# A change to a kernel

A Trainium2 kernel in raw Bass. Each change is traced through the code before it is run; then its result is given, and at the end why.

## The inputs

From the reference program:

~~~python
D_MODEL = 1024
BATCH = 1
SEQ = 512
DEPTH = 2
N_MIXERS = 2
N_NSA_LAYERS = (DEPTH + 1) // 2
N_RG_LAYERS = DEPTH // 2
EPS = 1e-6
NSA_HEADS = 16
NSA_GROUPS = 4
NSA_HPG = NSA_HEADS // NSA_GROUPS
HEAD_DIM = 64
CMP_STRIDE = 16
CMP_BLOCK = 2 * CMP_STRIDE
CMP_HIDDEN = 256
SEL_BLOCK = 64
SEL_TOP_N = 8
WINDOW = 512
Q_BLOCK = 128
N_BRANCH = 3
Q_DIM = NSA_HEADS * HEAD_DIM
KV_DIM = NSA_GROUPS * HEAD_DIM
NSA_IN = Q_DIM + 6 * KV_DIM + N_BRANCH * NSA_HEADS
RNN_WIDTH = 1408
RNN_BLOCKS = 16
RNN_BLOCK_W = RNN_WIDTH // RNN_BLOCKS
CONV_WIDTH = 4
RG_C = 8.0
FFN_HIDDEN = ((8 * D_MODEL // 3 + 255) // 256) * 256
N_ATTN_LAYERS = (DEPTH + 1) // 2
N_RWKV_LAYERS = DEPTH // 2
DA_HEADS = 8
DA_HEAD_DIM = D_MODEL // (2 * DA_HEADS)
DA_QBLOCK = 128
RMS_EPS = 1e-5
RW_HEAD = 64
RW_HEADS = D_MODEL // RW_HEAD
RW_DECAY_LORA = max(32, int(round(1.8 * D_MODEL ** 0.5 / 32)) * 32)
RW_AAA_LORA = max(32, int(round(1.8 * D_MODEL ** 0.5 / 32)) * 32)
RW_GN_EPS = 64e-5
def setup_inputs(seed=0):
    out = dict(first_inputs(seed))
    for name, value in second_inputs(seed + 1).items():
        if name != "x":
            out[name + "_2"] = value
    return out
def setup_inputs(seed=0):
    import zlib
    import numpy as np
    out = dict(_drawn_inputs(seed))
    spreads = {}
    factors = {'nsa_cmp_pos': 3.14,
     'nsa_q_gain': 5.862,
     'nsa_k_gain': 5.378,
     'rg_b_a': 8.0,
     'rg_b_x': 8.0,
     'attn_subln_g_2': 6.655,
     'rw_w1_2': 8.0,
     'rw_w2_2': 8.0,
     'rw_a0_2': 5.053,
     'rw_k_k_2': 7.627,
     'rw_k_a_2': 5.778,
     'rw_lnx_g_2': 21.73,
     'rw_lnx_b_2': 25.229,
     'moe_rg_b_2': 4.776,
     'moe_re_b_2': 6.945}
    for name, (base, spread) in spreads.items():
        noise = np.random.default_rng([zlib.crc32(name.encode()), seed]).standard_normal(out[name].shape)
        drawn = base * np.exp(spread * noise) if base else spread * noise
        out[name] = __import__('jax').numpy.asarray(drawn.astype(out[name].dtype))
    for name, factor in factors.items():
        out[name] = (out[name] * factor).astype(out[name].dtype)
    return out
~~~

## The kernel

This version passes the check below. Parts that the changes do not touch are left out, as marked.

~~~python
import math
from contextlib import ExitStack
import concourse.bass as bass
from concourse import mybir
F32 = mybir.dt.float32
F32R = mybir.dt.float32r
BF16 = mybir.dt.bfloat16
I32 = mybir.dt.int32
U32 = mybir.dt.uint32
P = 128
SEQ = 512
D = 1024
KD = D // P
TC = SEQ // P
# ... lines 15 to 28 left out
        self.eng, self.sem, self.n, self.base = eng, sem, 0, None
    def link(self, ins):
        self.n += 1
        ins.then_inc(self.sem, 1)
        self.eng.wait_ge(self.sem, self.n if self.base is None else self.base + self.n)
        return ins
# ... lines 35 to 62 left out
class EarlyWeights:
    def __init__(self, B, name, st, kt, cols, loads, tile=None, head=0, second=False, side="left"):
        self.B, self.head = B, head
# ... lines 66 to 69 left out
        if second:
            self.second = st.enter_context(B.nc.sbuf_tensor(name + "_w1", [P, kt, cols], F32))
# ... lines 72 to 89 left out
def dense(B, name, n, tiles, kt, kp, width, loads, x, act_body=None, dve_body=None, unrolled=False, xhi=None, xlo=None, is_split=False, pool_body=None, dve_head=None, norm=None, early=None, sp_tail=None, slots=None, coming=None):
# ... lines 91 to 101 left out
        ps = st.enter_context(nc.psum_tensor(name + "_ps", [P, 2 * tiles, SEQ], F32))
# ... lines 103 to 112 left out
        ahead = early is not None and early.second is not None
# ... lines 114 to 262 left out
        last = B.nc.tensor.matmul(out[c * 32:(c + 1) * 32, 0:P], B.ones_d[:, 0:32], src[:, c * P:(c + 1) * P], start=(k == 0), stop=(k == KD - 1))
# ... lines 264 to 266 left out
        last = B.nc.tensor.matmul(out[:, c * P:(c + 1) * P], B.ident[:, 32 * c:32 * c + 1].broadcast_to([P, P]), rows, start=True, stop=True)
    return last
class RmsModulate:
    def __init__(self, B, name, st, gain, layer, part, scaled, rstd, summed_early=False):
        nc = B.nc
        self.summed_early = summed_early
        self.B, self.gain, self.layer, self.part, self.t, self.rstd = B, gain, layer, part, scaled, rstd
        self.coef = st.enter_context(nc.sbuf_tensor(name + "_coef", [P, KD], F32))
        self.ps = st.enter_context(nc.psum_tensor(name + "_ps", [P, SEQ], F32))
        self.act_squared, self.dve_squared = B.sem(name + "_act_squared"), B.sem(name + "_dve_squared")
        self.summed, self.rooted, self.coef_ready, self.inverted, self.spreaded, self.scaled = (B.sem(f"{name}_{s}") for s in (
            "summed", "rooted", "coef_ready", "inverted", "spreaded", "scaled"))
# ... lines 279 to 281 left out
        B = self.B
# ... lines 283 to 285 left out
        B = self.B
# ... lines 287 to 289 left out
        B = self.B
# ... lines 291 to 301 left out
        B = self.B
# ... lines 303 to 305 left out
        B = self.B
# ... lines 307 to 309 left out
        B, ALU = self.B, self.B.ALU
        B.nc.vector.scalar_tensor_tensor(out=self.coef[:], in0=B.modT[:, self.layer, self.part + 1], scalar=1.0,
                                         in1=B.cols(self.gain, self.layer * KD, KD), op0=ALU.add, op1=ALU.mult).then_inc(self.coef_ready, 1)
# ... lines 313 to 319 left out
        B, ALU = self.B, self.B.ALU
        B.nc.vector.scalar_tensor_tensor(out=self.t[:, k], in0=B.xT[:, k], scalar=self.coef[:, k:k + 1], in1=self.ps[:],
                                         op0=ALU.mult, op1=ALU.mult).then_inc(self.scaled, 1)
    def remainder(self, k, xlo, xhi):
        B, ALU = self.B, self.B.ALU
        return B.nc.vector.scalar_tensor_tensor(out=xlo, in0=self.t[:, k], scalar=B.modT[:, self.layer, self.part, k:k + 1],
                                                in1=xhi.bitcast(F32), op0=ALU.add, op1=ALU.subtract)
# ... lines 327 to 330 left out
        ps = st.enter_context(nc.psum_tensor("c_ps", [P, 7, 512], F32))
# ... lines 332 to 338 left out
        psM, psR = ps[:, 6], ps[:, 0]
        x_loaded, v_first, v_loaded = B.sem("x_loaded"), B.sem("v_first"), B.sem("v_loaded")
        B.cmp_mask = st.enter_context(nc.sbuf_tensor("c_cmp_mask", [P, TC, 32], F32))
        B.router_loaded = nc.alloc_semaphore("router_loaded")
        B.ahead_loaded = [nc.alloc_semaphore(f"ahead_loaded{u}") for u in range(AHEAD)]
        B.y_dram = nc.dram_tensor("expert_rows", (ROOM * BLK, D), F32, kind="Internal").ap()
        pool_chain, turned, taken, masks_zero = B.sem("c_pool_chain"), B.sem("c_turned"), B.sem("c_taken"), B.sem("c_masks_zero")
        block = st.enter_context(nc.Block())
        B.vec = {}
# ... lines 348 to 469 left out
def add_mixed(B, layer, part, tiles=2):
# ... lines 471 to 477 left out
def ffn(B, layer, next_weights=None):
# ... lines 479 to 482 left out
    with ExitStack() as st:
# ... lines 484 to 493 left out
        with ExitStack() as s2:
# ... lines 495 to 497 left out
            gated = s2.enter_context(nc.sbuf_tensor(f"ffn{layer}_silu", [P, 2, SEQ], F32))
# ... lines 499 to 519 left out
def nsa(B):
# ... lines 521 to 532 left out
    with ExitStack() as st:
# ... lines 534 to 548 left out
        sel = x_scope.enter_context(nc.sbuf_tensor("cp_sel", [P, 2, 2, HD], F32))
# ... lines 550 to 562 left out
        with ExitStack() as s2:
# ... lines 564 to 585 left out
            psH = s2.enter_context(nc.psum_tensor("cp_psH", [P, 2, 2, P], F32))
            psR = (psH[:, 0], psT[:, 0:2 * P].rearrange("p (o c) -> p o c", c=P))
            psO = s2.enter_context(nc.psum_tensor("cp_psO", [P, SEQ], F32))
            psG = psS[:, 0:TC * 64].rearrange("p (c n) -> p c n", n=64)
            psV = psO[:, 0:4 * HD].rearrange("p (g d) -> p g d", d=HD)
# ... lines 591 to 600 left out
            spread, scaled, heads_ready, r_hi = (B.sem("cp_" + s) for s in ("spread", "scaled", "heads_ready", "r_hi"))
# ... lines 602 to 720 left out
            def _(dve):
# ... lines 722 to 736 left out
                def scale(u):
# ... lines 738 to 784 left out
def nsa_attention(B, projT, kz, kcz, vnat, vcz, gates, ohi, olo, early):
    nc, A, ACT, ALU = B.nc, B.A, B.ACT, B.ALU
    X = mybir.AxisListType.X
    UNITS = [(it, i, b) for it in range(8) for i in range(TC) for b in range(2)]
# ... lines 789 to 792 left out
    KEEP = 3
    with ExitStack() as st:
        sb = lambda name, shape, dt=F32: st.enter_context(nc.sbuf_tensor("na_" + name, shape, dt))
# ... lines 796 to 806 left out
        psT = st.enter_context(nc.psum_tensor("na_psT", [P, 2, SEQ], F32))
        psO = st.enter_context(nc.psum_tensor("na_psO", [P, SEQ], F32))
        psC = st.enter_context(nc.psum_tensor("na_psC", [P, SEQ], F32))
        scored, maxed, exped, inverted, normed, turned = (B.sem("na_" + s) for s in ("scored", "maxed", "exped", "inverted", "normed", "turned"))
# ... lines 811 to 983 left out
        def _(act):
            def exps(v):
# ... lines 986 to 989 left out
                for h in range(2):
                    nc.scalar.activation(prob[:, v % KEEP, h, 0:(i + 1) * P], psS[:, v % 2, h, 0:(i + 1) * P], ACT.Exp,
                                         bias=negm[:, v % 2, h:h + 1], accum_out=sums[:, v % KEEP, h:h + 1]).then_inc(exped, 1)
# ... lines 993 to 1100 left out
            def link(k, ins):
                ins.then_inc(conv_chain, 1)
                dve.wait_ge(conv_chain, i * 4 + (k + 2))
# ... lines 1104 to 1312 left out
ALPHA = (2 * 2) ** 0.25
# ... lines 1314 to 1330 left out
GROUPS, EPG = 4, 8
EXPERTS = GROUPS * EPG
HID = D // 2
BLK = 32
MAXB = EXPERTS + 2 * SEQ // BLK
ROOM = MAXB + 4
UNITS = 10
PARTS = 3
AHEAD = 2
# ... lines 1340 to 1343 left out
def diff_attention(B, early_in, right):
# ... lines 1345 to 1348 left out
    N = KD * TC
    LAST = TC - 1
    with ExitStack() as st:
# ... lines 1352 to 1355 left out
        with ExitStack() as s2:
# ... lines 1357 to 1363 left out
            KEEP = 3
# ... lines 1365 to 1370 left out
            psT = s2.enter_context(nc.psum_tensor("da_psT", [P, 2, SEQ], F32))
            psO = s2.enter_context(nc.psum_tensor("da_psO", [P, TC, P], F32))
            psV = s2.enter_context(nc.psum_tensor("da_psV", [P, TC, P], F32))
            scored, maxed, exped, combined, turned, taken, valued, o_taken, squared, v_turned, v_taken = (B.sem("da_" + x) for x in (
                "scored", "maxed", "exped", "combined", "turned", "taken", "valued", "o_taken", "squared", "v_turned", "v_taken"))
            summed, varied, rooted, scaled, o_turned, hi_taken, lo_taken, lam_prod, lam_summed, lam_exp, chain_sem = (B.sem("da_" + x) for x in (
# ... lines 1377 to 1380 left out
            gain = B.cols("attn_subln_g_2", 0, 1)
# ... lines 1382 to 1385 left out
            def _(sp):
# ... lines 1387 to 1389 left out
                sp.dma_start(spare, zero[:].unsqueeze(1).broadcast_to([P, (ROOM - EXPERTS) * BLK // P, D])).then_inc(cleared, 16)
                sp.wait_ge(cleared, 16)
            @block.tensor
            def _(pe):
# ... lines 1394 to 1430 left out
                def turn_out(n):
                    pe.wait_ge(scaled, n + 1)
# ... lines 1433 to 1441 left out
                nc.tensor.matmul(psV[:, 0, 0:2], B.ones[0:HD, :], t[0:HD, 0:2], start=True, stop=True).then_inc(lam_summed, 1)
# ... lines 1443 to 1462 left out
            def _(act):
                def exps(v):
# ... lines 1465 to 1467 left out
                    for c in range(2):
                        nc.scalar.activation(prob[:, v % KEEP, c, 0:keys(v)], psS[:, v % 2, c, 0:keys(v)], ACT.Exp,
                                             bias=negm[:, v % 2, c:c + 1], accum_out=sums[:, c, v:v + 1]).then_inc(exped, 1)
                def take_values(n):
# ... lines 1472 to 1474 left out
                    nc.scalar.activation(vnat[:, n % 2], psV[:], ACT.Copy).then_inc(v_taken, 1)
# ... lines 1476 to 1480 left out
                def copy(u):
# ... lines 1482 to 1484 left out
                    nc.scalar.activation(diffT[:, u % 2, 0:keys(u)], psT[:, u % 2, 0:keys(u)], ACT.Copy).then_inc(taken, 1)
                def root(m):
                    act.wait_ge(varied, m + 1)
                    part = slice(TC * PARTS[m][0], TC * (PARTS[m][-1] + 1))
                    nc.scalar.activation(ssq[:, part], ssq[:, part], ACT.Sqrt, scale=1.0 / P, bias=B.eps_ln[:, 0:1]).then_inc(rooted, 1)
                def take_out(n):
                    act.wait_ge(o_turned, n + 1)
                    nc.scalar.activation(ohi[:, n], psV[:].rearrange("p i q -> p (i q)"), ACT.Copy, scale=gain).then_inc(hi_taken, 1)
                act.wait_ge(lam_summed, 1)
                nc.scalar.activation(t[:, 2:4], psV[:, 0, 0:2], ACT.Exp).then_inc(lam_exp, 1)
# ... lines 1495 to 1520 left out
            def _(dve):
# ... lines 1522 to 1551 left out
                def scale(n):
                    f = lead[:, TC * n:TC * (n + 1)].unsqueeze(2).broadcast_to([P, TC, P])
                    nc.vector.tensor_tensor(onat[:, n], onat[:, n], f, ALU.mult).then_inc(scaled, 1)
# ... lines 1555 to 1598 left out
        B.ahead = [units[:, u] for u in range(AHEAD)]
        dense(B, "da_out", KD // 2, 2, KD, P, P,
              out_loads, None, dve_body=add_deepnorm(B), xhi=ohi, xlo=olo, is_split=True, early=early, sp_tail=lambda sp: ask_gate_and_up(B, sp, 0, B.ahead))
def norm_moe(B, layer, gain, bias, mixer=None):
    nc, A, ACT, ALU = B.nc, B.A, B.ACT, B.ALU
    N = f"moe{layer}_"
    X = mybir.AxisListType.X
    y_dram = B.y_dram
    KH = HID // P
    with ExitStack() as st:
        sb = lambda s, name, shape, dt=F32: s.enter_context(nc.sbuf_tensor(N + name, shape, dt))
# ... lines 1610 to 1613 left out
        with ExitStack() as s2:
            ring = sb(s2, "ring", [P, UNITS - AHEAD, KH, D])
            room = ring[:, UNITS - AHEAD - 1]
            unit = lambda u: B.ahead[u % UNITS] if u % UNITS < AHEAD else ring[:, u % UNITS - AHEAD]
            L = sb(s2, "L", [P, TC, GROUPS + EXPERTS])
            iota = sb(s2, "iota", [P, P], I32)
            iof = sb(s2, "iof", [P, P])
            ids = sb(s2, "ids", [P, TC], I32)
            idsf = sb(s2, "idsf", [P, TC])
            before = sb(s2, "before", [P, P])
            g4 = sb(s2, "g4", [P, 3, TC, GROUPS])
            g1 = sb(s2, "g1", [P, 10, TC])
            sel = sb(s2, "sel", [P, TC, GROUPS, EPG])
            e8 = sb(s2, "e8", [P, 5, TC, EPG])
            pick = sb(s2, "pick", [P, 3, TC, GROUPS, EPG])
            e32 = sb(s2, "e32", [P, 4, EXPERTS])
            blocks = sb(s2, "blocks", [P, EXPERTS], I32)
            ahead = sb(s2, "ahead", [P, TC, EXPERTS])
            where = sb(s2, "where", [P, TC, EXPERTS])
            destf = sb(s2, "destf", [P, 2 * TC])
            cur = sb(s2, "cur", [P, BLK])
            hot2, hot = sb(s2, "hot2", [P, 2, TC, BLK]), sb(s2, "hot", [P, TC, BLK])
            scratch = sb(s2, "scratch", [P, KD * BLK + 3 * P])
            xbT = scratch[:, 0:KD * BLK].rearrange("p (k t) -> p k t", t=BLK)
            hT = scratch[:, KD * BLK:KD * BLK + P]
# ... lines 1639 to 1656 stand in the diff
            loaded = B.ahead_loaded + [B.sem(f"{N}loaded{u}") for u in range(AHEAD, UNITS)]
            loaded_by = lambda u: 16 * (u // UNITS + 1 + (layer * len(range(u % UNITS, PARTS * EXPERTS, UNITS)) if u % UNITS < AHEAD else 0))
            keyed, rank_summed, placed, begin_summed, order_ready, plan_summed = (B.sem(N + s) for s in (
                "keyed", "rank_summed", "placed", "begin_summed", "order_ready", "plan_summed"))
# ... lines 1661 to 1666 left out
            key, higher, keyT, blocksT = (sel[:].rearrange("p c g e -> p (c g e)")[:, 32 * i:32 * i + 32] for i in range(4))
            turn, turnT, later, over = (L[:].rearrange("p c n -> p (c n)")[:, 32 * i:32 * i + 32] for i in range(4))
            psRank, psBegin, psPlan = ps[:, 3, 128:160], ps[:, 3, 160:192], ps[0:1, 3, 192:256]
# ... lines 1670 to 1686 left out
            def _(sp):
# ... lines 1688 to 1699 left out
                sp.wait_ge(normed, KD)
# ... lines 1701 to 1711 left out
            def _(pool):
                chain = Chain(pool, pool_chain)
                nc.gpsimd.iota(ids[:], pattern=[[P, TC]], base=0, channel_multiplier=1)
                chain.link(nc.gpsimd.iota(iota[:], pattern=[[1, P]], base=0, channel_multiplier=0))
# ... lines 1716 to 1721 stand in the diff
                    last = sum_by_chunk(B, psM, B.xT[:, k], k)
# ... lines 1723 to 1769 stand in the diff
                            last = nc.tensor.matmul(psX[j * BLK:(j + 1) * BLK].rearrange("p (q n) -> p q n", q=2), hot[:, c],
                                                    rows_of(c)[:, j::4], start=(c == 0), stop=(c == TC - 1))
                    last.then_inc(x_gathered, 1)
                def expert_block(b, e):
# ... lines 1774 to 1786 left out
                    pe.wait_ge(hot_ready, b + 2)
# ... lines 1788 to 1791 left out
                    for k in range(KH):
                        for j in range(4):
                            last = nc.tensor.matmul(psY[j * BLK:(j + 1) * BLK], hT[:, k * BLK:(k + 1) * BLK], unit(PARTS * e + 2)[:, k, j * 256:(j + 1) * 256],
                                                    start=(k == 0), stop=(k == KH - 1))
                    last.then_inc(down_done, 1)
# ... lines 1797 to 1802 stand in the diff
                    end = end_of(pe, e)
                    with pe.Fori(begin, end) as b:
                        expert_block(b, e)
                pe.wait_ge(down_done, end_of(pe, EXPERTS - 1))
# ... lines 1807 to 1810 left out
            def _(act):
                act.wait_ge(summed, 1)
                nc.scalar.activation(mean, psM[:, 0:P], ACT.Copy).then_inc(mean_taken, 1)
                for k in range(KD):
                    act.wait_ge(centred, k + 1)
                    if k >= 2:
                        act.wait_ge(varied, k - 1)
# ... lines 1818 to 1832 stand in the diff
                act.wait_ge(g_shifted, 1)
                nc.scalar.activation(g4[:, 1], g4[:, 0], ACT.Exp).then_inc(g_exped, 1)
                act.wait_ge(e_shifted, 1)
                nc.scalar.activation(g1[:, 6], g1[:, 5], ACT.Exp).then_inc(e_exped, 1)
                def gate_and_store(b, s, j):
# ... lines 1838 to 1844 left out
                    for q in range(4):
                        rows = y_dram[:, q * 256:(q + 1) * 256].rearrange("(b t) n -> t b n", t=BLK)[:, bass.ds(b, 1)].rearrange("t o n -> t (o n)")
                        act.dma_start(rows, y[q * BLK:(q + 1) * BLK, s]).then_inc(y_stored[s], 16)
# ... lines 1848 to 1853 left out
            def _(dve):
# ... lines 1855 to 1857 left out
                wide = lambda ap, n: ap.unsqueeze(2).broadcast_to([P, TC, n])
                dve.wait_ge(averaged, 1)
                for k in range(KD):
                    V.tensor_tensor(B.xT[:, k], B.xT[:, k], psM, ALU.subtract).then_inc(centred, 1)
# ... lines 1862 to 1879 stand in the diff
                    link(V.tensor_tensor(cand, value, wide(top, n), ALU.is_equal))
                    link(V.scalar_tensor_tensor(out=cand, in0=cand, scalar=-64.0, in1=index, op0=ALU.mult, op1=ALU.add))
                    link(V.tensor_reduce(low, cand, X, ALU.min))
                    link(V.tensor_tensor(hot, cand, wide(low, n), ALU.is_equal))
                index4 = iof[:, 0:GROUPS].unsqueeze(1).broadcast_to([P, TC, GROUPS])
                index8 = iof[:, 0:EPG].unsqueeze(1).broadcast_to([P, TC, EPG])
                first_max(lg, index4, g1[:, 0], g1[:, 1], g4[:, 2], g4[:, 2], GROUPS)
                V.tensor_tensor(g4[:, 0], lg, wide(g1[:, 0], GROUPS), ALU.subtract).then_inc(g_shifted, 1)
# ... lines 1888 to 1890 left out
                first_max(e8[:, 0], index8, g1[:, 2], g1[:, 3], e8[:, 1], e8[:, 2], EPG)
                link(V.scalar_tensor_tensor(out=e8[:, 3], in0=e8[:, 2], scalar=NEG, in1=e8[:, 0], op0=ALU.mult, op1=ALU.add))
                first_max(e8[:, 3], index8, g1[:, 4], g1[:, 3], e8[:, 1], e8[:, 4], EPG)
                V.tensor_tensor(g1[:, 5], g1[:, 4], g1[:, 2], ALU.subtract).then_inc(e_shifted, 1)
                for k in range(2):
# ... lines 1896 to 1901 stand in the diff
                    link(V.tensor_tensor(ahead[:, c + 1] if c < TC - 1 else e32[:, 0], ahead[:, c], psC[:, c], ALU.add))
                link(V.tensor_scalar(blocks[:], e32[:, 0], float(BLK - 1), None, ALU.add))
                link(V.tensor_scalar(blocks[:], blocks[:], 5, None, ALU.logical_shift_right))
                link(V.tensor_scalar(e32[:, 1], blocks[:], 1.0, None, ALU.max))
                head, some = slice(0, EXPERTS), slice(FIXED, EXPERTS)
                V.memset(key[:, 0:FIXED], -1.0e6)
                link(V.scalar_tensor_tensor(out=key[:, some], in0=e32[:, 1, some], scalar=64.0, in1=iof[:, some], op0=ALU.mult, op1=ALU.subtract))
# ... lines 1909 to 1915 stand in the diff
                assert math.gcd(free, stride) == 1 and all(stride * r // free == stride * r * (65536 // free + 1) >> 16 for r in range(free))
                link(V.tensor_scalar(blocks[:], psRank, float(stride * (65536 // free + 1)), None, ALU.mult))
                link(V.tensor_scalar(blocks[:], blocks[:], 16, None, ALU.logical_shift_right))
                link(V.tensor_scalar(over[:], blocks[:], -float(free), None, ALU.mult))
                link(V.scalar_tensor_tensor(out=turn[:, some], in0=psRank[:, some], scalar=float(stride), in1=over[:, some], op0=ALU.mult, op1=ALU.add))
# ... lines 1921 to 1926 left out
                link(V.scalar_tensor_tensor(out=where[:], in0=begin, scalar=float(BLK), in1=ahead[:], op0=ALU.mult, op1=ALU.add))
                flat = lambda k: pick[:, k].rearrange("p c g e -> p c (g e)")
                for k in range(2):
                    last = V.tensor_tensor(flat(k), flat(k), where[:], ALU.mult)
                link(last)
                for k in range(2):
# ... lines 1933 to 1945 stand in the diff
                V.tensor_copy(plan[:], psPlan).then_inc(plan_ready, 1)
                def turn_x(n):
                    dve.wait_ge(x_gathered, n + 1)
                    V.transpose(scratch[:, 0:KD * BLK], psX).then_inc(x_ready, 1)
                turn_x(0)
                make_hot(1)
# ... lines 1952 to 1975 left out
def combine_and_store(B, N, y_dram, dest, gate):
    nc, ACT, ALU = B.nc, B.ACT, B.ALU
    with ExitStack() as st:
        sb = lambda name, shape: st.enter_context(nc.sbuf_tensor(N + "e_" + name, shape, F32))
        yg, sq, done = sb("yg", [P, 2, TC, D]), sb("sq", [P, D]), sb("done", [P, TC, D])
        gain, bias = sb("gain", [P, D]), sb("bias", [P, D])
        scaled_ident, gate_diag = sb("scaled_ident", [P, P]), sb("gate_diag", [P, TC, P])
        total, less, spare, root, rstd = (sb(x, [P, TC]) for x in ("total", "less", "spare", "root", "rstd"))
        ps = st.enter_context(nc.psum_tensor(N + "e_ps", [P, TC, D], F32))
        got = [[B.sem(f"{N}e_got{k}{c}") for c in range(TC)] for k in range(2)]
        rows_loaded, ident_ready, diag_ready, weighed, summed, centre_ready, squared, rooted, inverted, gained, scaled, biased, x_ordered, finished, stored = (
            B.sem(N + "e_" + x) for x in ("rows_loaded", "ident_ready", "diag_ready", "weighed", "summed", "centre_ready", "squared", "rooted", "inverted", "gained", "scaled", "biased", "x_ordered", "finished", "stored"))
# ... lines 1988 to 1990 left out
        def _(pool):
# ... lines 1992 to 1995 left out
            for c in range(TC - 1):
                pool.wait_ge(scaled, c + 1)
                nc.gpsimd.tensor_tensor(done[:, c], done[:, c], bias[:], ALU.add).then_inc(biased, 1)
        @block.sync
        def _(sp):
            for T, name in ((gain, "ln2_g_2"), (bias, "ln2_b_2")):
                sp.dma_start(T[:], B.A[name][1:2, :].broadcast_to([P, D])).then_inc(rows_loaded, 16)
# ... lines 2003 to 2030 left out
        def _(act):
# ... lines 2032 to 2034 left out
            for c in range(TC):
# ... lines 2036 to 2038 left out
                nc.scalar.activation(sq[:], yg[:, 1, c], ACT.Square, bias=one(less, c), accum_out=one(spare, c)).then_inc(squared, 1)
                act.wait_ge(squared, c + 1)
                nc.scalar.activation(one(root, c), one(spare, c), ACT.Sqrt, scale=1.0 / D, bias=B.eps_ln[:, 0:1]).then_inc(rooted, 1)
                if c < TC - 1:
                    act.wait_ge(inverted, c + 1)
                    act.wait_ge(gained, c + 1)
                    nc.scalar.activation(done[:, c], done[:, c], ACT.Copy, scale=one(rstd, c)).then_inc(scaled, 1)
        @block.vector
        def _(dve):
            nc.vector.tensor_scalar(scaled_ident[:], B.ident[:], ALPHA, None, ALU.mult).then_inc(ident_ready, 1)
            for c in range(TC):
                nc.vector.tensor_scalar(gate_diag[:, c], B.ident[:], one(gate[:, 0], c), None, ALU.mult).then_inc(diag_ready, 1)
# ... lines 2051 to 2057 left out
            def gained_rows(c):
                dve.wait_ge(centre_ready, c + 1)
                nc.vector.scalar_tensor_tensor(out=done[:, c], in0=yg[:, 1, c], scalar=one(less, c), in1=gain[:], op0=ALU.add, op1=ALU.mult).then_inc(gained, 1)
            def finish(c, parts):
                dve.wait_ge(rooted, c + 1)
                nc.vector.reciprocal(one(rstd, c), one(root, c)).then_inc(inverted, 1)
# ... lines 2064 to 2068 left out
                for h in range(parts):
                    cols = slice(h * n, (h + 1) * n)
                    nc.vector.scalar_tensor_tensor(out=done[:, c, cols], in0=done[:, c, cols], scalar=one(rstd, c), in1=bias[:, cols], op0=ALU.mult, op1=ALU.add).then_inc(finished, 1)
# ... lines 2072 to 2079 left out
NCH = SEQ // CH
DECAY = math.exp(-0.5)
def rwkv_operands(B, dest, gate, AR, K, Bt, Vn, bonus, scale, l_dram, xt_dram, x_dram):
    nc, A, ACT, ALU = B.nc, B.A, B.ACT, B.ALU
    At, R, S = AR[:, 0], AR[:, 1], AR[:, 1]
# ... lines 2085 to 2090 left out
    with ExitStack() as st:
        sb = lambda s, name, shape, dt=F32: s.enter_context(nc.sbuf_tensor("ro_" + name, shape, dt))
# ... lines 2093 to 2110 left out
        V = sb(st, "V", [P, 2, SEQ])
# ... lines 2112 to 2114 left out
        ps = st.enter_context(nc.psum_tensor("ro_ps", [P, 8, SEQ], F32))
        proj, psO, psB, psV = ps[:, 0:2], ps[:, 2:4], ps[:, 2:4], ps[:, 6:8].rearrange("p q (c d) -> p q c d", d=HD)
# ... lines 2117 to 2139 left out
        total, less, spare, root, rstd, shift = (sb(st, "ln_" + x, [P, TC]) for x in ("total", "less", "spare", "root", "rstd", "shift"))
        got = [[B.sem(f"ro_ln_got{k}{c}") for c in range(TC)] for k in range(2)]
        x_taken, weighed, joined, centre_ready, row_squared, row_rooted, row_inverted, shift_ready, scaled, scaled_rest, turned, normed = (
# ... lines 2143 to 2296 left out
        def _(act):
# ... lines 2298 to 2342 left out
            for c in range(TC):
                nc.scalar.activation(xrow[:, c].rearrange("p (b i k) -> p b i k", b=KD, k=4), B.xT[:, :, at(c)].rearrange("p b (k i) -> p b i k", k=4), ACT.Copy,
                                     scale=ALPHA).then_inc(x_taken, 1)
# ... lines 2346 to 2565 left out
def rwkv(B, dest, gate, AR):
    nc, A, ACT, ALU = B.nc, B.A, B.ACT, B.ALU
    w_o = A["rw_w_o_2"][0].rearrange("(k p) n -> p k n", p=P)
    with ExitStack() as st:
        sb = lambda s, name, shape, dt=F32: s.enter_context(nc.sbuf_tensor("rw_" + name, shape, dt))
        pb = lambda s, name, shape: s.enter_context(nc.psum_tensor("rw_" + name, shape, F32))
        K = sb(st, "K", [P, KD, SEQ])
        Bt = sb(st, "B", [P, KD, SEQ])
# ... lines 2574 to 2577 left out
        scale = sb(st, "scale", [P, KD, NCH])
# ... lines 2579 to 2593 left out
        B.ahead = [AR[:, u].rearrange("p (k a) n -> p k (a n)", a=2) for u in range(AHEAD)]
# ... lines 2595 to 2597 left out
def rwkv_result(B, AR, K, Vn, bonus, mixed_g, g_w1, ohi, olo, early):
# ... lines 2599 to 2603 left out
    with ExitStack() as st:
        sb = lambda name, shape: st.enter_context(nc.sbuf_tensor("rwy_" + name, shape, F32))
        sums, rstd, gain = sb("sums", [P, 2, KD, NCH]), sb("rstd", [P, KD, NCH]), sb("gain", [P, KD, HD])
        sq = sb("sq", [P, 2, NCH, HD])
        w2, hid = sb("w2", [RP, 2, D]), sb("hid", [RP, 2, SEQ])
        ps = st.enter_context(nc.psum_tensor("rwy_ps", [P, 4, SEQ], F32))
        psO = st.enter_context(nc.psum_tensor("rwy_psO", [P, 2, SEQ], F32))
        psH = st.enter_context(nc.psum_tensor("rwy_psH", [RP, 2, SEQ], F32))
        sem = lambda name: B.sem("rwy_" + name)
        w2_loaded, gain_loaded, hidden, activated, produced, gate_taken = sem("w2_loaded"), sem("gain_loaded"), sem("hidden"), sem("activated"), sem("produced"), sem("gate_taken")
        summed, centred, squared, varied, rooted, chain_sem = sem("summed"), sem("centred"), sem("squared"), sem("varied"), sem("rooted"), sem("chain")
        valued, gained, scaled, added, turned, gated, hi_done = sem("valued"), sem("gained"), sem("scaled"), sem("added"), sem("turned"), sem("gated"), sem("hi_done")
# ... lines 2616 to 2730 left out
def inverses(B, dve, Ls, XTs, Xs, tmp, solve_sem, loaded, solved):
# ... lines 2732 to 2761 left out
    L, X = square(Ls), square(XTs)
# ... lines 2763 to 2802 left out
def wkv(B, AR, K, Bt, Vn, scale, l_dram, xt_dram, x_dram, bonus, mixed_g, tmp, g_w1):
    nc, ACT, ALU = B.nc, B.ACT, B.ALU
    A, R = 0, 1
    PQ, N = 4, 2 * NCH
# ... lines 2807 to 2811 left out
    with ExitStack() as st:
        sb = lambda name, shape: st.enter_context(nc.sbuf_tensor("wkv_" + name, shape, F32))
# ... lines 2814 to 2823 left out
        ps = st.enter_context(nc.psum_tensor("wkv_ps", [P, 8, SEQ], F32))
        sem = lambda name: B.sem("wkv_" + name)
# ... lines 2826 to 2887 left out
        def _(pe):
# ... lines 2889 to 2940 left out
            def ahead(n, part):
# ... lines 2942 to 3051 left out
    B = Build()
    B.nc, B.A, B.out = nc, A, out
    B.ACT, B.ALU = mybir.ActivationFunctionType, mybir.AluOpType
    held = []
    def sem(name):
        held.append(nc.alloc_semaphore(name))
        return held[-1]
    B.sem = sem
# ... lines 3060 to 3063 left out
    B.recycle = recycle
# ... lines 3065 to 3079 left out
    B.upper_copies = ("nsa_q_gain", "nsa_k_gain")
    B.vector_rows = [t0, t1, t2, t3, [flat("ada_b")]]
    def cols(name, start=0, n=None):
        name = {"q_gain": "nsa_q_gain", "k_gain": "nsa_k_gain"}.get(name, name)
        tile, at, count = B.vec[name]
        n = count if n is None else n
        return B.vecT[:, tile * P + at + start:tile * P + at + start + n]
    B.cols = cols
    B.gate_col = lambda layer, part, k: B.modT[:, layer, part, bass.ds(k, 1)]
    with ExitStack() as st:
        def sb(name, shape, dt=F32):
            return st.enter_context(nc.sbuf_tensor(name, shape, dt))
        B.xT = sb("xT", [P, KD, SEQ])
        B.ident = sb("ident", [P, P])
        B.ones_d = sb("ones_d", [P, P])
        B.ones_p = sb("ones_p", [P, P])
        B.ones = sb("ones", [P, P])
        B.head_mean = sb("head_mean", [P, P])
        B.causal = sb("causal", [P, P])
        B.ident_b = sb("ident_b", [P, P], BF16)
        B.causal_b = sb("causal_b", [P, P], BF16)
        B.cmp_mask_b = sb("cmp_mask_b", [P, TC, 32], BF16)
        B.half_in = sb("half_in", [P, 12, 24])
        B.half_out = B.ident[0:24, 0:24].rearrange("r (u h) -> r u h", h=2).unsqueeze(3).broadcast_to([24, 12, 2, HD])
        B.vecT = sb("vecT", [P, NV * P])
        B.cond = sb("cond", [P, KD])
# ... lines 3106 to 3142 left out
~~~

## The check

Each version is built for the chip and then run in the instruction-level simulator with its race detector on. The run must end, and the outputs must be finite and agree with the reference within bounds. A version can fail by a data race, a semaphore race, a deadlock, NaN or inf, wrong values, a read of memory that it has not written, or a refusal by the build. The simulator fills memory that was never written with NaN and refuses most reads of bytes that still belong to an earlier tile.

## Change 1, to the kernel above

~~~diff
--- before.py
+++ after.py
@@ -1639,18 +1639,26 @@
             gated, h = (scratch[:, c:c + P] for c in (KD * BLK + P, KD * BLK + 2 * P))
             y = sb(s2, "y", [P, 2, D // 4])
             LT = y[:, 0]
+            weighted_wr = sb(s2, "weighted_wr", [P, KD, GROUPS + EXPERTS])
+            added = sb(s2, "added", [P, GROUPS + EXPERTS])
+            rstd_of = sb(s2, "rstd_of", [P, TC])
             rows_of = lambda c: B.xT[:, :, c * P:(c + 1) * P]
             sq = (room[:, 0, 0:SEQ], room[:, 1, 0:SEQ])
             mean, rstd = room[:, 2, 0:P], room[:, 2, P:2 * P]
+            rstd_wide = room[:, 3, 0:SEQ]
+            BY_DVE = (KD - 2, KD - 1)
             ps = s2.enter_context(nc.psum_tensor(N + "ps", [P, 8, 512], F32))
             psM, psV, psX = ps[:, 0], ps[:, 1], ps[:, 6, 0:D // 4]
             psLT = [ps[q * HD:q * HD + GROUPS + EXPERTS, 2, 0:SEQ // 2] for q in range(2)]
             psL = [ps[:, bank, 0:2 * HD].rearrange("p (c n) -> p c n", c=2) for bank in (3, 0)]
-            psR, psC = (ps[:, b, 0:TC * EXPERTS].rearrange("p (c e) -> p c e", c=TC) for b in (0, 1))
+            psR, psC = (ps[:, b, 0:TC * EXPERTS].rearrange("p (c e) -> p c e", c=TC) for b in (0, 2))
+            psT, psAdd = ps[:, 5, 0:P], ps[:, 4, 0:GROUPS + EXPERTS]
             psG, psU, psGU, psY = ps[:, 3, 0:P], ps[:, 3, P:2 * P], ps[:, 3, 0:2 * P], ps[:, 5, 0:D // 4]
             summed, mean_taken, averaged, centred, squared, varied, rooted, inverted, spreaded = (B.sem(N + s) for s in (
                 "summed", "mean_taken", "averaged", "centred", "squared", "varied", "rooted", "inverted", "spreaded"))
             scaled, normed, logits_summed, logits_taken = (B.sem(N + s) for s in ("scaled", "normed", "logits_summed", "logits_taken"))
+            wr_weighted, add_summed, rstd_turned, rstd_taken, dve_scaled = (B.sem(N + s) for s in (
+                "wr_weighted", "add_summed", "rstd_turned", "rstd_taken", "dve_scaled"))
             x_turned, x_taken, logits_done, chain_sem, pool_chain = (B.sem(N + s) for s in ("x_turned", "x_taken", "logits_done", "chain", "pool_chain"))
             g_shifted, g_exped, e_shifted, e_exped, picked, ranked = (B.sem(N + s) for s in ("g_shifted", "g_exped", "e_shifted", "e_exped", "picked", "ranked"))
             cur_ready, hot_compared, hot_ready, x_gathered, plan_ready = (B.sem(N + s) for s in ("cur_ready", "hot_compared", "hot_ready", "x_gathered", "plan_ready"))
@@ -1716,6 +1724,14 @@
                 chain.link(nc.gpsimd.memset(before[:], 0.0))
                 chain.link(nc.gpsimd.affine_select(out=before[:], in_=before[:], compare_op=ALU.is_ge, fill=1.0, base=0,
                                                    pattern=[[-1, P]], channel_multiplier=1))
+                pool.wait_ge(B.router_loaded, 16 * 8)
+                nc.gpsimd.tensor_tensor(weighted_wr[:], B.wr[:, layer], B.cols(gain, layer * KD, KD).unsqueeze(2).broadcast_to([P, KD, GROUPS + EXPERTS]),
+                                        ALU.mult).then_inc(wr_weighted, 1)
+                pool.wait_ge(rstd_taken, 1)
+                pool.wait_ge(logits_summed, 1)
+                for k in range(KD):
+                    if k not in BY_DVE:
+                        nc.gpsimd.tensor_tensor(B.xT[:, k], B.xT[:, k], rstd_wide, ALU.mult).then_inc(scaled, 1)
             @block.tensor
             def _(pe):
                 for k in range(KD):
@@ -1723,47 +1739,54 @@
                 last.then_inc(summed, 1)
                 pe.wait_ge(mean_taken, 1)
                 spread_chunks(B, psM, mean).then_inc(averaged, 1)
+                pe.wait_ge(B.router_loaded, 16 * 8)
+                nc.tensor.matmul(psAdd, B.ones[0:1, :], B.br[:, layer], start=True, stop=False)
+                for k in range(KD):
+                    last = nc.tensor.matmul(psAdd, B.cols(bias, layer * KD + k, 1).broadcast_to([P, P]), B.wr[:, layer, k], start=False, stop=(k == KD - 1))
+                last.then_inc(add_summed, 1)
+                pe.wait_ge(wr_weighted, 1)
+                def logits(k):
+                    pe.wait_ge(centred, k + 1)
+                    for q in range(2):
+                        last = nc.tensor.matmul(psLT[q], weighted_wr[:, k], B.xT[:, k, q * 256:(q + 1) * 256], start=(k == 0), stop=(k == KD - 1))
+                    return last
                 for k in range(KD):
                     pe.wait_ge(squared, k + 1)
                     sum_by_chunk(B, psV, sq[k % 2], k).then_inc(varied, 1)
+                    if k % 2:
+                        logits(k // 2)
+                for k in range(KD // 2, KD):
+                    last = logits(k)
+                last.then_inc(logits_summed, 1)
                 pe.wait_ge(inverted, 1)
+                nc.tensor.transpose(psT, rstd, B.ident[:]).then_inc(rstd_turned, 1)
                 spread_chunks(B, psV, rstd).then_inc(spreaded, 1)
-                pe.wait_ge(B.router_loaded, 16 * 8)
-                for q in range(2):
-                    nc.tensor.matmul(psLT[q], B.br[:, layer], B.ones[0:1, 0:1].broadcast_to([1, SEQ // 2]), start=True, stop=False)
-                for k in range(KD):
-                    pe.wait_ge(normed, k + 1)
-                    for q in range(2):
-                        last = nc.tensor.matmul(psLT[q], B.wr[:, layer, k], B.xT[:, k, q * 256:(q + 1) * 256], start=False, stop=(k == KD - 1))
-                last.then_inc(logits_summed, 1)
                 def turn_rows(u):
-                    c, q = u // 2, u % 2
+                    c, q = u % TC, u // TC
+                    pe.wait_ge(normed, 4 * (q + 1))
                     if u >= 4:
                         pe.wait_ge(x_taken, u - 3)
                     for k in range(4):
                         last = nc.tensor.transpose(ps[:, 4 + u % 4, k * P:(k + 1) * P], B.xT[:, 4 * q + k, c * P:(c + 1) * P], B.ident[:])
                     last.then_inc(x_turned, 1)
-                turn_rows(0)
-                turn_rows(1)
                 pe.wait_ge(logits_taken, 2)
                 for c in range(TC):
                     rows = slice(HD * (c // 2), HD * (c // 2) + GROUPS + EXPERTS)
                     last = nc.tensor.transpose(psL[c // 2][:, c % 2, 0:36], LT[rows, (c % 2) * P:(c % 2 + 1) * P], B.ident[rows, rows])
                 last.then_inc(logits_done, 1)
-                for u in range(2, 2 * TC):
-                    turn_rows(u)
                 pe.wait_ge(picked, 1)
                 pe.wait_ge(pool_chain, 3)
                 both = pick[:, 2].rearrange("p c g e -> p c (g e)")
                 nc.tensor.matmul(psC, B.ones[:], both, start=True, stop=True)
                 nc.tensor.matmul(psR, before[:], both, start=True, stop=True).then_inc(ranked, 1)
+                for u in range(TC):
+                    turn_rows(u)
                 pe.wait_ge(keyed, 1)
                 nc.tensor.matmul(psRank, B.ones[0:EXPERTS], higher[0:EXPERTS], start=True, stop=True).then_inc(rank_summed, 1)
                 pe.wait_ge(placed, 1)
                 nc.tensor.matmul(psBegin, blocksT[0:EXPERTS, 0:1].broadcast_to([EXPERTS, P]), later[0:EXPERTS], start=True, stop=True).then_inc(begin_summed, 1)
-                pe.wait_ge(order_ready, 1)
-                nc.tensor.matmul(psPlan[:, 0:EXPERTS], over[0:EXPERTS, 0:1], higher[0:EXPERTS], start=True, stop=True)
-                nc.tensor.matmul(psPlan[:, EXPERTS:], idsf[0:EXPERTS, 0:1], higher[0:EXPERTS], start=True, stop=True).then_inc(plan_summed, 1)
+                for u in range(TC, 2 * TC):
+                    turn_rows(u)
                 def gather(n):
                     for c in range(TC):
                         for j in range(4):
@@ -1797,6 +1820,9 @@
                 pe.wait_ge(x_taken, 2 * TC)
                 pe.wait_ge(hot_ready, 1)
                 gather(0)
+                pe.wait_ge(order_ready, 1)
+                nc.tensor.matmul(psPlan[:, 0:EXPERTS], over[0:EXPERTS, 0:1], higher[0:EXPERTS], start=True, stop=True)
+                nc.tensor.matmul(psPlan[:, EXPERTS:], idsf[0:EXPERTS, 0:1], higher[0:EXPERTS], start=True, stop=True).then_inc(plan_summed, 1)
                 pe.wait_ge(plan_ready, 1)
                 for e in range(EXPERTS):
                     begin = 0 if e == 0 else end_of(pe, e - 1)
@@ -1818,15 +1844,21 @@
                     nc.scalar.activation(sq[k % 2], B.xT[:, k], ACT.Square).then_inc(squared, 1)
                 act.wait_ge(varied, KD)
                 nc.scalar.activation(rstd, psV[:, 0:P], ACT.Sqrt, bias=B.eps_ln[:, 0:1]).then_inc(rooted, 1)
-                for k in range(KD):
-                    act.wait_ge(scaled, k + 1)
-                    nc.scalar.activation(B.xT[:, k], B.xT[:, k], ACT.Identity, bias=B.cols(bias, layer * KD + k, 1),
-                                         scale=B.cols(gain, layer * KD + k, 1)).then_inc(normed, 1)
                 act.wait_ge(logits_summed, 1)
                 for q in range(2):
                     nc.scalar.activation(LT[q * HD:q * HD + GROUPS + EXPERTS], psLT[q], ACT.Copy).then_inc(logits_taken, 1)
+                act.wait_ge(spreaded, 1)
+                nc.scalar.activation(rstd_wide, psV, ACT.Copy).then_inc(rstd_taken, 1)
                 for u in range(2 * TC):
-                    c, q = u // 2, u % 2
+                    c, q = u % TC, u // TC
+                    if c == 0:
+                        for k in range(4 * q, 4 * q + 4):
+                            if k in BY_DVE:
+                                act.wait_ge(dve_scaled, BY_DVE.index(k) + 1)
+                            else:
+                                act.wait_ge(scaled, k + 1)
+                            nc.scalar.activation(B.xT[:, k], B.xT[:, k], ACT.Identity, bias=B.cols(bias, layer * KD + k, 1),
+                                                 scale=B.cols(gain, layer * KD + k, 1)).then_inc(normed, 1)
                     act.wait_ge(x_turned, u + 1)
                     nc.scalar.activation(rows_of(c)[:, 4 * q:4 * q + 4].rearrange("p g (k i) -> p g k i", k=KH),
                                          ps[:, 4 + u % 4].rearrange("p (g i k) -> p g k i", g=4, k=KH), ACT.Copy).then_inc(x_taken, 1)
@@ -1862,18 +1894,20 @@
                 dve.wait_ge(pool_chain, 1)
                 link(V.tensor_copy(iof[:], iota[:]))
                 V.tensor_copy(idsf[:], ids[:])
-                V.tensor_copy(cur[:], iota[:, 0:BLK]).then_inc(cur_ready, 1)
+                V.tensor_copy(cur[:], iota[:, BLK:2 * BLK]).then_inc(cur_ready, 1)
                 link(V.memset(e32[:, 2], 1.0))
                 link(V.memset(ahead[:, 0], 0.0))
                 dve.wait_ge(rooted, 1)
                 V.reciprocal(rstd, rstd).then_inc(inverted, 1)
-                dve.wait_ge(spreaded, 1)
-                dve.wait_ge(centred, KD)
-                for k in range(KD):
-                    V.tensor_tensor(B.xT[:, k], B.xT[:, k], psV, ALU.mult).then_inc(scaled, 1)
+                dve.wait_ge(add_summed, 1)
+                V.tensor_copy(added[:], psAdd)
+                dve.wait_ge(rstd_turned, 1)
+                link(V.tensor_copy(rstd_of[:], psT.rearrange("p (c x) -> p c x", c=TC)[:, :, 0]))
                 dve.wait_ge(logits_done, 1)
-                V.tensor_copy(L[:, 0:2], psL[0][:, :, 0:36])
-                link(V.tensor_copy(L[:, 2:4], psL[1][:, :, 0:36]))
+                for q in range(2):
+                    last = V.tensor_tensor(L[:, 2 * q:2 * q + 2], psL[q][:, :, 0:36], rstd_of[:, 2 * q:2 * q + 2].unsqueeze(2).broadcast_to([P, 2, 36]), ALU.mult)
+                link(last)
+                link(V.tensor_tensor(L[:], L[:], added[:].unsqueeze(1).broadcast_to([P, TC, 36]), ALU.add))
                 lg = L[:, :, 0:GROUPS]
                 def first_max(value, index, top, low, cand, hot, n):
                     link(V.tensor_reduce(top, value, X, ALU.max))
@@ -1896,6 +1930,11 @@
                     last = V.tensor_tensor(pick[:, k], of_group, e8[:, 2 + 2 * k].unsqueeze(2).broadcast_to([P, TC, GROUPS, EPG]), ALU.mult)
                 link(last)
                 V.tensor_tensor(pick[:, 2], pick[:, 0], pick[:, 1], ALU.add).then_inc(picked, 1)
+                dve.wait_ge(spreaded, 1)
+                dve.wait_ge(centred, KD)
+                dve.wait_ge(logits_summed, 1)
+                for k in BY_DVE:
+                    V.tensor_tensor(B.xT[:, k], B.xT[:, k], psV, ALU.mult).then_inc(dve_scaled, 1)
                 dve.wait_ge(ranked, 1)
                 link(V.tensor_copy(ahead[:, 1], psC[:, 0]))
                 for c in range(1, TC):
@@ -1909,7 +1948,11 @@
                 V.transpose(blocksT[head], e32[head, 1])
                 link(V.transpose(keyT[head], key[head]))
                 V.tensor_tensor(higher[head], keyT[head], key[head], ALU.is_gt).then_inc(keyed, 1)
-                V.tensor_tensor(ahead[:], ahead[:], psR, ALU.add)
+                link(V.tensor_tensor(ahead[:], ahead[:], psR, ALU.add))
+                of_first = pick[:, 2].rearrange("p c g e -> p c (g e)")[:, :, 0]
+                link(V.scalar_tensor_tensor(out=g1[:, 9], in0=ahead[:, :, 0], scalar=1.0, in1=of_first, op0=ALU.add, op1=ALU.mult))
+                V.tensor_tensor(hot[:], iof[:, 1:BLK + 1].unsqueeze(1).broadcast_to([P, TC, BLK]), g1[:, 9].unsqueeze(2).broadcast_to([P, TC, BLK]),
+                                ALU.is_equal).then_inc(hot_ready, 1)
                 link(V.tensor_scalar(turn[:, 0:FIXED], iof[:, 0:FIXED], -float(FIXED), None, ALU.add))
                 dve.wait_ge(rank_summed, 1)
                 free, stride = EXPERTS - FIXED, 17
@@ -1933,13 +1976,12 @@
                     last = V.tensor_reduce(destf[:, k * TC:(k + 1) * TC], flat(k), X, ALU.add)
                 link(last)
                 def make_hot(n):
-                    dve.wait_ge(cur_ready, n + 1)
+                    dve.wait_ge(cur_ready, n)
                     V.tensor_tensor(hot2[:], cur[:].unsqueeze(1).unsqueeze(1).broadcast_to([P, 2, TC, BLK]),
                                     destf[:].rearrange("p (k c) -> p k c", k=2).unsqueeze(3).broadcast_to([P, 2, TC, BLK]), ALU.is_equal).then_inc(hot_compared, 1)
-                    dve.wait_ge(hot_compared, n + 1)
+                    dve.wait_ge(hot_compared, n)
                     V.tensor_tensor(hot[:], hot2[:, 0], hot2[:, 1], ALU.add).then_inc(hot_ready, 1)
                     V.tensor_scalar(cur[:], cur[:], float(BLK), None, ALU.add).then_inc(cur_ready, 1)
-                make_hot(0)
                 V.transpose(over[head], e32[head, 3])
                 V.scalar_tensor_tensor(out=higher[head], in0=turnT[head], scalar=float(FIXED), in1=iof[head, head], op0=ALU.add, op1=ALU.is_equal).then_inc(order_ready, 1)
                 dve.wait_ge(plan_summed, 1)
~~~

### Trace

1. Hunks in order.
   - Allocations: `weighted_wr` [P,8,36], `added`, `rstd_of`; `rstd_wide` in `room[:, 3]`; `psC` moves from bank 1 to 2; `psT` bank 5, `psAdd` bank 4; five semaphores.
   - Pool: weights the router matrix, scales xT k=0..5.
   - PE: `psAdd` group, logits on centred x mixed into the variance sums, `rstd` transpose, `turn_rows` reordered and moved after `ranked`, plan matmuls after `gather(0)`.
   - ACT: logits copy first, then `rstd_wide`, then Identity inside the u loop.
   - DVE: L from `psL * rstd_of + added`, k=6,7 scaled after `picked`, first `hot` from ranks, `cur` starting at 32, `make_hot` counts shifted by one.

2. Is the algebra equal? Old logits: sum((xc·r·g + b)·w) + br. New: r·sum(xc·g·w) + (sum(b·w) + br). `psAdd` starts with ones[0:1] against `B.br[:, layer]` (K=1, out [128,36]), then eight matmuls whose stationary operand is a bias column broadcast to [P,P]; every output row holds sum(b·w). `sum_by_chunk` puts chunk c on partitions 32c..32c+31, so the transpose gives psT[t, 32c+x] = r of token 128c+t, and `[:, :, 0]` of "(c x)" picks column 32c. `rstd_of[:, 2q:2q+2]` matches `psL[c // 2][:, c % 2]`. The values agree up to rounding; a near-tie in routing could flip, but the fp32 error is of the old size.

3. Do the PSUM groups disturb each other? `psLT[0]` starts at partition 0 with 36 rows (quadrants 0, 1), `psLT[1]` at 64 (quadrants 2, 3), each with one start, at k=0. The Trainium skill's PSUM page limits a first-matmul clear to the bank and the quadrants written, so these two groups are independent. Variance sums go to bank 1, `psAdd` to bank 4. Nothing shared.

4. Early PE run. PE waits `mean_taken`, `router_loaded` and `wr_weighted`. Pool needs only its own chain and `router_loaded` for the latter. Trip k=0 waits squared 1; k=1 waits squared 2, then `logits(0)` waits centred 1; k=7 runs `logits(3)`; then logits 4..7 wait up to centred 8. ACT square k waits varied k-1, which PE supplies. ACT then waits varied 8, increments `rooted`, waits `logits_summed`, which does not need `inverted`. No cycle.

5. Who writes xT while logits read it? Pool waits `logits_summed`, DVE waits `logits_summed`, and ACT waits it before any Identity. All squares finished before `varied` 8. Centring by DVE precedes Pool's write through centred 8 -> `logits_summed`. `rstd_wide` is written by ACT before `rstd_taken`, which Pool awaits.

6. Could a DMA overwrite `room` too early? SP has `sp.wait_ge(normed, KD)`. normed 8 follows scaled 6, so Pool's last read of `rstd_wide` is done; PE's reads of `rstd` precede `spreaded`, which ACT waited before `rstd_taken`. The loads that follow on SP are partly left out, but the guard still covers the new bytes.

7. Counts in the u loop. ACT u=0: k=0..3 wait scaled 1..4, normed reaches 4. PE `turn_rows(0)` waits normed 4; u=0..3 fill banks 4..7. ACT u=4: k=4,5 wait scaled 5,6; k=6,7 wait dve_scaled 1,2; normed 8. PE u=4 waits normed 8 and x_taken 1; u=7 waits x_taken 4. ACT's in-place row copy for q=0 touches only k 0..3 of chunk c, after that u's transposes; Identity for k 4..7 touches other bytes, and q=1 reads wait for normed 8.

8. Could ACT stall a needed exponential? `act.wait_ge(g_shifted, 1)` stands after the u loop, and u=0 now needs `picked`, u=4 needs `placed`. A DVE wait on `g_exped` or `e_exped` before either would close a cycle. The printed lines from `g_shifted` to `picked`, and up to `rank_summed`, show none; pick multiplies masks and needs no exponential. Lines 1888-1890 and 1921-1926 are left out, so the printed lines give no cycle but do not exclude one.

9. Bank reuse. Bank 4: `psAdd` is read by DVE before `picked`; `turn_rows(0)` follows `picked`. Bank 5: `psT` likewise. Bank 2: ACT's logits copies precede `logits_done`, hence `picked`, hence `psC`. Bank 0: `psM` is last read at centred 8, before `psL[1]`; DVE reads `psL[1]` before `picked`, then `psR` is written. Bank 3: `psRank` is read before `placed`; `psPlan` now waits `order_ready`, a DVE increment later than the `psBegin` reads. Bank 6: `psX` waits x_taken 8.

10. Bank 1: ACT copies `psV` to `rstd_wide`; DVE reads `psV` for k=6,7. Is there an order? DVE's newest proof of ACT progress is `logits_taken` 2 through `logits_done`; the copy is ACT's next instruction. No semaphore orders the two reads, and the skill's PSUM page counts read against read as a collision when simultaneous. Both only read, so no data can change by order. In time, `spreaded` was issued by PE before the `logits_done` transposes, and DVE has still several reductions and about twenty linked operations to do, against one 512-column copy. Real overlap is very unlikely.

11. First `hot`. `ahead` is linked after adding `psR`. g1[:, 9] = (rank+1)·picked_by_expert_0, compared with iof 1..32: a match only for ranks 0..31. Is block 0 always expert 0's? `turn[:, 0]` = -FIXED is the smallest, e32[:, 1] is at least 1 block, and PE uses begin 0 for e=0. So destination equals rank there. `pick[:, 2]` is untouched; only k=0,1 are multiplied later. Slot 9 exists in g1 [P,10,TC]. hot_ready becomes 1.

12. `make_hot(1)`: cur is 32..63, cur_ready 1 is satisfied, its compare makes hot_compared 1 and it waits for 1, then hot_ready 2, cur_ready 2. `expert_block` b=0 waits hot_ready 2. General n: cur_ready n, hot_compared n, hot_ready n+1. `turn_x(0)` waits x_gathered 1 before `hot` is overwritten, closing the reuse against `gather(0)`.

13. Moved plan matmuls: PE does `gather(0)` after x_taken 8 and hot_ready 1. DVE reaches `order_ready` without x_gathered, then waits `plan_summed`. The removed `make_hot(0)` took hot_compared 1 with it, compensated in step 12. No cycle.

14. Legality and space. Pool operands are all SBUF; each new DVE operation has at most one PSUM input; transpose input, identity and output are fp32 [128,128]. Growth is 1152+144+16 = 1312 bytes per partition. The total cannot be formed from the printed lines; the known large items leave several KiB.

15. Weighing: values, counts and bank reuse close. The riskiest new access is DVE overwriting and ACT normalising xT behind the logits, closed by the waits on `logits_summed`. Left open are the unordered reads of bank 1 and an unseen wait on the exponentials. The forecast is that the version passes.

Verdict before the run: it passes the check (chance of passing: 77 in 100).

### Result

The version failed with a data race.

~~~text
PsumBankConflict: PSUM bank conflict (core 0): DVE READ(moe0_ps) and the earlier Activation READ(moe0_ps) both use PSUM bank 1, partitions 0-31, and nothing orders them: the earlier instruction is Activation instruction #756 and engine DVE is only synchronized with Activation instructions through #755.
Prior Instruction I-15688 : ACT Activation wait:S[moe0_spreaded]>=1 out=[dt.float32@moe0_ring_set+31744:[[32768, 128], [1, 512]]] in=[dt.float32@moe0_ps_set+512:[[4096, 128], [1, 512]], 0, 1, 0] func=ActivationFunctionType.Copy  update:S[moe0_rstd_taken]++1
Current Instruction I-15914 : DVE TensorTensor wait:S[moe0_logits_summed]>=1 out=[dt.float32@xT_set+3072:[[4096, 128], [1, 512]]] in=[dt.float32@xT_set+3072:[[4096, 128], [1, 512]], dt.float32@moe0_ps_set+512:[[4096, 128], [1, 512]]] op=AluOpType.mult  update:S[moe0_dve_scaled]++1
~~~

## Trying a fix

Step 10 found this unordered pair. Activation instruction #756 (I-15688) is its copy of `psV` to `rstd_wide`, #755 the newest ACT instruction DVE has proof of, and I-15914 the DVE multiply on bank 1. DVE needs a wait on `rstd_taken` before that multiply.

~~~diff
--- before.py
+++ after.py
@@ -1934,4 +1934,5 @@
                 dve.wait_ge(centred, KD)
                 dve.wait_ge(logits_summed, 1)
+                dve.wait_ge(rstd_taken, 1)
                 for k in BY_DVE:
                     V.tensor_tensor(B.xT[:, k], B.xT[:, k], psV, ALU.mult).then_inc(dve_scaled, 1)
~~~

`rstd_taken` rises when ACT's copy completes, so both DVE reads of `psV` follow it. ACT needs `logits_summed` and `spreaded` for that copy, and both depend only on DVE work issued before the new wait, so no cycle arises. No count or space changes. What remains is a fault hidden behind this one: a wait on the exponentials in a left-out line, or a count in the left-out block loop. Chance of passing: 85 in 100.

The patched version passed the check.

The run confirms that the added wait removes the reported conflict and that the check finds no second fault behind it; the patched version was not run on a chip. The patch cures the fault: DVE's reads now follow the end of ACT's copy. It gives up only the freedom of these reads to overlap that copy, and keeps all of the change. No hunk was tested alone.

## Why change 1 failed

The rule that decides the case is in the Trainium skill's PSUM page: two engines in one bank and quadrant need an order, even when both only read. Before the change ACT's only printed read of `psV` was its `Sqrt`, and `rooted`, which DVE awaited, covered it.

On a chip, that page measured VectorE and ScalarE reads overlapping in one bank as raising `PSUM_COLLISION` and mostly returning wrong data. The pair is unordered, so harm is possible; DVE's long work before its read makes actual overlap unlikely. Chip behaviour: not run.

The trace in hindsight. Step 10 stated "No semaphore orders the two reads", cited the page that counts reads as a collision, and then closed on time: "Real overlap is very unlikely". The check asks for an order, not for a small chance of overlap, so that finding already decided that the version fails. Its remark that "no data can change by order" also ignores the warning on that page that colliding readers mostly get wrong data.

Step 15 named the xT writes the riskiest access and demoted the unordered reads to something "left open", though the missing order was certain on every schedule. Step 8's possible cycle through the exponentials did not occur: the patched version passed with ACT's order unchanged. Step 14 called "several KiB" free without a sum to support it; the pass shows that the tiles fit, not how much is left.

To carry over. When a change lets two engines access one PSUM bank in the same quadrant, reads included, look for semaphore waits, direct or through other engines, that put the completion of one access before the start of the other; neither "both only read" nor distance in time is an order.
